# A change to a kernel

A Trainium2 kernel in raw Bass. Each change is traced through the code before it is run; then its result is given, and at the end why.

## The inputs

From the reference program:

~~~python
D_MODEL = 1024
BATCH = 1
SEQ = 1024
DEPTH = 1
CONV_WIDTH = D_MODEL // 2
CONV_K = 3
N_HEADS = 4
HEAD_DIM = D_MODEL // 16
V_DIM = 2 * HEAD_DIM
ATTN_WIDTH = N_HEADS * V_DIM
N_BRANCH = 2
D_FF = 4 * D_MODEL
Q_BLOCK = 128
EPS = 1e-6
IN_WIDTH = 3 * CONV_WIDTH + 3 * ATTN_WIDTH + N_BRANCH * D_MODEL
kernel_name = "hybrid_shortconv_diffattn_alibi_encoder"
_drawn_inputs = setup_inputs
def setup_inputs(seed: int = 0) -> dict:
    key = jax.random.key(seed)
    ks = jax.random.split(key, 12)
    f32 = jnp.float32
    n = lambda k, shp: jax.random.normal(k, shp, dtype=f32)
    return {
        "x": n(ks[0], (BATCH, SEQ, D_MODEL)),
        "w_in": n(ks[1], (DEPTH, D_MODEL, IN_WIDTH)) * D_MODEL ** -0.5,
        "b_gate": 0.01 * n(ks[2], (DEPTH, N_BRANCH, D_MODEL)),
        "conv_w": n(ks[3], (DEPTH, CONV_K, CONV_WIDTH)) * CONV_K ** -0.5,
        "w_conv_out": n(ks[4], (DEPTH, CONV_WIDTH, D_MODEL)) * CONV_WIDTH ** -0.5,
        "lambda_qk": 0.1 * n(ks[5], (DEPTH, 4, HEAD_DIM)),
        "subln_g": 1.0 + 0.02 * n(ks[6], (DEPTH, V_DIM)),
        "w_attn_out": n(ks[7], (DEPTH, ATTN_WIDTH, D_MODEL)) * ATTN_WIDTH ** -0.5,
        "w_o": n(ks[8], (DEPTH, D_MODEL, D_MODEL)) * D_MODEL ** -0.5,
        "norm_g": 1.0 + 0.02 * n(ks[9], (DEPTH, 4, D_MODEL)),
        "w_ff1": n(ks[10], (DEPTH, D_MODEL, D_FF)) * D_MODEL ** -0.5,
        "w_ff2": n(ks[11], (DEPTH, D_FF, D_MODEL)) * D_FF ** -0.5,
    }
def setup_inputs(seed=0):
    import zlib
    import numpy as np
    out = dict(_drawn_inputs(seed))
    spreads = {}
    factors = {'b_gate': 8.0, 'subln_g': 5.575}
    for name, (base, spread) in spreads.items():
        noise = np.random.default_rng([zlib.crc32(name.encode()), seed]).standard_normal(out[name].shape)
        drawn = base * np.exp(spread * noise) if base else spread * noise
        out[name] = __import__('jax').numpy.asarray(drawn.astype(out[name].dtype))
    for name, factor in factors.items():
        out[name] = (out[name] * factor).astype(out[name].dtype)
    return out
~~~

## The kernel

This version passes the check below. Parts that the changes do not touch are left out, as marked.

~~~python
from contextlib import ExitStack
import concourse.bass as bass
from concourse import mybir
ALU = mybir.AluOpType
ACT = mybir.ActivationFunctionType
F32 = mybir.dt.float32
F32R = mybir.dt.float32r
P = 128
D = 1024
S = 1024
KT = D // P
TT = S // P
HALF = 512
NH = S // HALF
CONV_K = 3
CT = D // 2 // P
HEADS = 4
HD = D // 16
QB = S // P
FF = 4 * D
FFC = 4
# ... lines 22 to 24 left out
SCALE = HD ** -0.5
SLOPES = [2.0 ** (-8.0 * (h + 1) / HEADS) for h in range(HEADS)]
RING = 2
PAR_G = 0
PAR_B = PAR_G + 4 * KT
PAR_C = PAR_B + 2 * KT
PAR_S = PAR_C + CONV_K * CT
NPAR = PAR_S + 1
COL_H, COL_B, COL_C = 0, CT * P, 2 * CT * P
COL_Q = 3 * CT * P
# ... lines 35 to 59 stand in the diff
          w_ff1, w_ff2, out):
    ctx = ExitStack()
    def sb(name, shape, dt=F32, scope=None):
        return (scope or ctx).enter_context(nc.sbuf_tensor(name, shape, dt))
    def sem(name):
        return ctx.enter_context(nc.semaphore(name))
    with ctx:
        act_hl = [sb("act_hi", [P, KT, S], F32R), sb("act_lo", [P, KT, S], F32R)]
        w_raw = [sb(f"w_raw{s}", [P, KT, P]) for s in range(RING)]
        w_hl = [[sb(f"w_hi{s}", [P, KT, P], F32R), sb(f"w_lo{s}", [P, KT, P], F32R)] for s in range(RING)]
# ... lines 70 to 79 stand in the diff
        weight2, eps, spare, maxima = small[:, 6:7], small[:, 7:8], small[:, 8:9], small[:, 10:12]
        dots, dot_exp, lam_diff = small[:, 12:14], small[:, 14:16], small[:, 16:17]
        with ExitStack() as scope:
            z = sb("z", [P, CT, S], scope=scope)
            o = sb("o", [P, HEADS, S], scope=scope)
            with ExitStack() as loop_scope:
                table = sb("alibi", [P, 2 * S - P], scope=loop_scope)
# ... lines 87 to 111 stand in the diff
        acc = sb("acc", [P, KT, S])
# ... lines 113 to 119 stand in the diff
        ost = [sb(f"ost{s}", [P, D]) for s in range(2)]
        psum = ctx.enter_context(nc.psum_tensor("psum", [P, 8, HALF], F32))
        SB, TBK = 2, 6
        gates = nc.dram_tensor("gates_scratch", [2, KT, P, S], F32, kind="Internal").ap()
        x_landed = [sem(f"x_landed{t}") for t in range(TT)]
        par_landed = sem("par_landed")
        setup = sem("setup")
        vec_setup = sem("vector_setup")
        par_t = sem("par_transposed")
# ... lines 129 to 135 stand in the diff
        xt_done = sem("x_transposed")
        u_hi = sem("u_hi")
        u_ready = sem("u_ready")
        w_landed = [sem(f"w_landed{s}") for s in range(RING)]
        w_hi = sem("w_hi_ready")
        w_split = sem("w_split")
        proj_done = sem("proj_done")
        qk_hi = sem("qk_hi")
        qk_ready = sem("qk_ready")
# ... lines 145 to 148 left out
        z_ready = sem("z_ready")
        bias_ready = sem("gate_bias_ready")
        gate_ready = sem("gate_ready")
        gate_stored = [sem(f"gate_stored{s}") for s in range(2)]
        tb_done = sem("tb_done")
        tb_hi = sem("tb_hi")
        tb_free = sem("tb_free")
        s_done = sem("scores_done")
        s_read = sem("scores_read")
        table_ready = sem("alibi_scaled")
        max_ready = sem("max_ready")
        exp_done = sem("exp_done")
        combine = sem("combine_steps")
        a_ready = sem("a_ready")
# ... lines 163 to 171 stand in the diff
        gate_landed = [sem(f"gate_landed{s}") for s in range(2)]
        br_done = sem("branches_done")
# ... lines 174 to 202 left out
        stored = [sem(f"stored{s}") for s in range(2)]
        x_tiles = x.rearrange("b (t p) d -> p (b t) d", p=P)
# ... lines 205 to 219 stand in the diff
                eng.wait_ge(semaphore, value)
# ... lines 221 to 259 stand in the diff
            sp.wait_ge(br_done, 4 * KT)
            for t in range(TT):
                sp.dma_start(x2[:, t], x_tiles[:, t]).then_inc(x2_landed, 16)
            with sp.Fori(0, CHUNKS) as i:
                for j in range(FFC):
                    load(i * FF_PANELS + (P_FF + j), j % RING,
                         (w_raw[j % RING][:], w1_t[:, :, bass.ds(i * (FFC * P) + j * P, P)]))
                for j in range(KT // 2):
                    slot = (FFC + j) % RING
# ... lines 269 to 277 left out
        def _(pool):
# ... lines 279 to 290 left out
            with pool.Fori(0, KT) as i:
                for h in range(NH):
                    pool.wait_ge(msq_ready, i * NH + (h + 1))
                    pool.wait_ge(msq_added, i * NH + (h + NH - 1))
                    nc.gpsimd.tensor_tensor(ssq[h][:], ssq[h][:], fsq[h][:], ALU.add).then_inc(msq_added, 1)
# ... lines 296 to 298 left out
        def _(pe):
            pe.sem_inc(m_ready, 2)
            pe.sem_inc(f_ready, 2)
            def product(bank, stat, moving, kts):
                terms = [(kt, a, b) for kt in kts for a, b in PASSES]
                for t, (kt, a, b) in enumerate(terms):
                    mm = nc.tensor.matmul(bank, stat(a, kt), moving(b, kt), start=(t == 0),
# ... lines 306 to 333 stand in the diff
                            pe.wait_ge(qk_ready, i * 4 + (3 + h))
                        elif kind == "h":
                            pe.wait_ge(vt_ready, i * 2 + (1 + h))
                        elif kind == "c":
# ... lines 338 to 367 stand in the diff
                            mm = nc.tensor.transpose(psum[:, TBK + k // 4, (k % 4) * P:(k % 4 + 1) * P],
                                                     src[:, k * P:(k + 1) * P], ident[:])
                        mm.then_inc(tb_done, 1)
                    elif kind == "AV":
# ... lines 372 to 393 stand in the diff
                    for h in range(NH):
                        for br in range(2):
                            pe.wait_ge(br_read, i * (4 * RING) + (4 * j + 2 * h + br + 1))
                            src = (z_hl, o_hl)[br]
                            product(psum[:, 2 * h + br], lambda a, kt: w_hl[j][a][:, CT * br + kt],
                                    lambda b, kt: src[b][:, kt, half_cols[h]], range(CT)).then_inc(br_done, 1)
            pe.wait_ge(br_read, 4 * KT + 4)
            pe.wait_ge(merged_ready, NH * KT)
            with pe.Fori(0, KT // RING) as i:
                for j in range(RING):
                    pe.wait_ge(w_split, i * RING + (P_WO + j + 1))
# ... lines 405 to 460 left out
            for t in range(TT):
                if t % 4 == 0:
                    pe.wait_ge(y_ready, KT * (t // 4 + 1))
                wait(pe, ost_ready[t % 2], 2 * (t // 2))
                for kt in range(KT):
                    mm = nc.tensor.transpose(psum[:, 2 * (t % 2) + kt // 4, (kt % 4) * P:(kt % 4 + 1) * P],
                                             m[:, kt, t * P:(t + 1) * P], ident[:])
# ... lines 468 to 473 stand in the diff
            def squares(n, src):
                wait(act, sq_summed, n - 1)
                nc.scalar.activation(fsq[n % 2][:], src, ACT.Square).then_inc(sq_ready, 1)
            act.wait_ge(dots_ready, 2)
# ... lines 478 to 511 stand in the diff
                                                 ).then_inc(h_ready, 1)
# ... lines 513 to 527 stand in the diff
                            nc.scalar.activation(e[c][:], e[c][:], ACT.Exp, scale=SCALE, bias=neg_max[:, c:c + 1],
                                                 accum_out=exp_sum[:, c:c + 1]).then_inc(exp_done, 1)
                    elif kind in ("VT", "T"):
# ... lines 531 to 561 stand in the diff
                    split_hi(i * RING + (P_BR + j + 1), (j + 1) % RING, i + (P_BR + j + 1) // RING)
            with act.Fori(0, KT // RING) as i:
                for j in range(RING):
                    for h in range(NH):
# ... lines 566 to 568 left out
                        nc.scalar.activation(fsq[h][:], psum[:, h], ACT.Square).then_inc(msq_ready, 1)
# ... lines 570 to 623 left out
        def _(dve):
            vec = nc.vector
            def lo_part(dst_hl, idx, src, semaphore, gain=None):
                hi, lo = dst_hl[0][idx].bitcast(F32), dst_hl[1][idx]
                if gain is None:
                    return vec.tensor_tensor(lo, src, hi, ALU.subtract).then_inc(semaphore, 1)
                return vec.scalar_tensor_tensor(out=lo, in0=src, scalar=gain, in1=hi, op0=ALU.mult,
                                                op1=ALU.subtract).then_inc(semaphore, 1)
            def split_lo(panel, slot):
                dve.wait_ge(w_hi, panel + 1)
                vec.tensor_tensor(w_hl[slot][1][:], w_raw[slot][:], w_hl[slot][0][:].bitcast(F32), ALU.subtract
                                  ).then_inc(w_split, 1)
            vec.memset(eps, EPS).then_inc(vec_setup, 1)
            dve.wait_ge(par_landed, 16 * 5)
            for c in range(2):
                wait(dve, dots_ready, c)
                vec.tensor_tensor_reduce(out=lq_junk[:], in0=lqk[:, 2 * c], in1=lqk[:, 2 * c + 1], scale=1.0,
                                         scalar=0.0, op0=ALU.mult, op1=ALU.add, accum_out=dots[:, c:c + 1]
                                         ).then_inc(dots_ready, 1)
# ... lines 643 to 655 stand in the diff
                dve.wait_ge(row_rstd, h + 1)
# ... lines 657 to 691 stand in the diff
                                    if tap == 0:
                                        dve.wait_ge(c_ready, i * 2 + 2)
                                        vec.tensor_scalar(one(z, i), win, wc, None, ALU.mult).then_inc(taps, 1)
                                    else:
                                        dve.wait_ge(taps, i * CONV_K + tap)
# ... lines 697 to 708 stand in the diff
                                              ).then_inc(table_ready, 1)
                        if n == 0:
                            dve.wait_ge(table_ready, i + 1)
                        dve.wait_ge(s_done, i * QB + (n + 1))
                        vec.memset(spare, 0.0)
                        start = S - P - P * n
                        for c in range(2):
                            ins = vec.tensor_tensor_reduce(
                                out=e[c][:], in0=psum[:, SB + 2 * c:SB + 2 * c + 2].rearrange("p b c -> p (b c)"),
                                in1=table[:, start:start + S], scale=1.0, scalar=-3.0e38, op0=ALU.add, op1=ALU.max,
                                accum_out=maxima[:, c:c + 1])
# ... lines 720 to 722 left out
                    elif kind == "C":
# ... lines 724 to 727 left out
                        vec.tensor_scalar(weight2, recip[:, 1:2], neg_lam, None, ALU.mult).then_inc(combine, 1)
                        dve.wait_ge(combine, blk * 3 + 2)
                        vec.tensor_scalar(e[1][:], e[1][:], weight2, None, ALU.mult).then_inc(combine, 1)
                        dve.wait_ge(combine, blk * 3 + 3)
                        vec.scalar_tensor_tensor(out=e[0][:], in0=e[0][:], scalar=recip[:, 0:1], in1=e[1][:],
                                                 op0=ALU.mult, op1=ALU.add).then_inc(a_ready, 1)
                    elif kind in ("VT", "T"):
                        dve.wait_ge(tb_hi, i * (QB + 1) + {"VT": 1, "T": 2 + n if n < 7 else 0}[kind])
                        if kind == "VT":
                            lo_part(v_hl, slice(None), tb_tiles, tb_free)
                        else:
                            lo_part(at_hl, (slice(None), slice(None), slice((n % 4) * P, (n % 4 + 1) * P)), tb_tiles,
                                    tb_free)
                    elif kind == "AV":
# ... lines 742 to 763 stand in the diff
                        n = NH * j + h
                        for br in range(2):
# ... lines 766 to 768 left out
                            vec.scalar_tensor_tensor(out=prod[br][:], in0=gate_in[h][:, br], scalar=1.0,
                                                     in1=psum[:, 2 * h + br], op0=ALU.add, op1=ALU.mult
# ... lines 771 to 873 left out
~~~

## The check

Each version is built for the chip and then run in the instruction-level simulator with its race detector on. The run must end, and the outputs must be finite and agree with the reference within bounds. A version can fail by a data race, a semaphore race, a deadlock, NaN or inf, wrong values, a read of memory that it has not written, or a refusal by the build. The simulator fills memory that was never written with NaN and refuses most reads of bytes that still belong to an earlier tile. The race detector takes semaphore waits and drains, with what follows from them, as order. Queue order serves between TensorE's matmuls and transposes, except in the row-tile case below; on another engine it does not order a compute instruction's write after an earlier compute instruction's read, whatever the distance. It also counts as data races, when nothing orders them, two engines on one PSUM bank and 32-partition quadrant, reads included; two matmuls from different row tiles of one tiling mode into one bank and quadrant; and two Pool instructions in which different Q7 cores both read or both write the same 16 partitions, the cores being counted from each operand's start partition. A wait on an engine's compute instruction covers its earlier compute instructions. Most reads of SBUF or PSUM bytes last written under another tensor's name are refused, padding included.

## Change 1, to the kernel above

~~~diff
--- before.py
+++ after.py
@@ -35,25 +35,35 @@
 COL_K = COL_Q + HEADS * P
 COL_V = COL_K + HEADS * P
 COL_G = COL_V + HEADS * P
-OPENING = [("q", 0), ("q", 1), ("k", 0), ("k", 1)]
-OPENING_WITH_TAIL = [("q", 0), ("C", 7), ("q", 1), ("T", 7), ("k", 0), ("AV", 1), ("k", 1)]
-REST = [("v", 0), ("v", 1), ("S", 0), ("M", 0), ("h", 0), ("C", 0), ("VT", 0), ("S", 1), ("h", 1), ("T", 0),
-        ("M", 1), ("c", 0), ("C", 1), ("S", 2), ("c", 1), ("T", 1), ("M", 2), ("b", 0), ("C", 2), ("S", 3),
-        ("b", 1), ("T", 2), ("M", 3), ("g", 0), ("C", 3), ("S", 4), ("g", 1), ("T", 3), ("M", 4), ("g", 2),
-        ("AV", 0), ("C", 4), ("S", 5), ("g", 3), ("T", 4), ("M", 5), ("g", 4), ("C", 5), ("S", 6), ("g", 5),
-        ("T", 5), ("M", 6), ("g", 6), ("C", 6), ("S", 7), ("g", 7), ("T", 6), ("M", 7)]
-TAIL = [("C", 7), ("T", 7), ("AV", 1)]
+TURN = [("q", 0), ("C", 7), ("q", 1), ("T", 7), ("k", 0), ("AV", 1), ("k", 1), ("v", 0), ("O", 1), ("v", 1),
+        ("S", 0), ("h", 0), ("VT", 0), ("M", 0), ("h", 1), ("C", 0), ("S", 1), ("c", 0), ("T", 0), ("M", 1),
+        ("c", 1), ("C", 1), ("S", 2), ("b", 0), ("T", 1), ("M", 2), ("b", 1), ("C", 2), ("S", 3), ("g", 0),
+        ("T", 2), ("M", 3), ("g", 1), ("C", 3), ("S", 4), ("T", 3), ("M", 4), ("g", 2), ("C", 4), ("AV", 0), ("S", 5),
+        ("T", 4), ("M", 5), ("g", 3), ("C", 5), ("O", 0), ("S", 6), ("T", 5), ("M", 6), ("C", 6), ("S", 7), ("T", 6),
+        ("M", 7)]
+FROM_LAST_HEAD = [("C", 7), ("T", 7), ("AV", 1), ("O", 1)]
+FIRST_TURN = [x for x in TURN if x not in FROM_LAST_HEAD]
+AFTER = [[("g", 0), ("C", 7), ("g", 1), ("T", 7), ("g", 2), ("AV", 1), ("ZS", 0), ("ZS", 1), ("g", 3), ("O", 1)],
+         [("ZS", 2), ("ZS", 3), ("g", 0), ("OS", 0), ("OS", 1), ("g", 1), ("OS", 2), ("OS", 3), ("g", 2), ("g", 3)]]
 PANELS = ["q", "k", "v", "h", "c", "b", "g"]
-HEAD_PANELS = 10
+GATE_PANELS = 2
+HEAD_PANELS = len(PANELS) - 1 + GATE_PANELS
 HEAD_UNITS = 2 * HEAD_PANELS
-TB_USES = 11
-TB = {("VT", 0): 0, ("AV", 0): 5, ("AV", 1): 10}
-TB.update({("T", t): 1 + t + (t > 3) for t in range(QB)})
+GATE_TURNS = 2 * KT // GATE_PANELS
+TB = {x: n for n, x in enumerate([x for x in FIRST_TURN if x[0] in ("VT", "T", "AV", "O")]
+                                 + [x for x in FROM_LAST_HEAD if x[0] != "C"])}
+TB_USES = len(TB)
 PASSES = ((0, 0), (0, 1), (1, 0))
-def unit_of(kind, n):
-    return 2 * PANELS.index(kind) + n
+def unit_of(i, kind, n, after=False):
+    if after:
+        return i * (2 * GATE_PANELS) + (2 * HEADS * (len(PANELS) - 1) + n)
+    return i * HEAD_UNITS + (2 * PANELS.index(kind) + n)
+def panel_of(i, kind, n, after=False, ahead=0):
+    per, first = (GATE_PANELS, HEADS * (len(PANELS) - 1)) if after else (HEAD_PANELS, PANELS.index(kind))
+    j = first + n // 2 + ahead
+    return i * per + j, j % RING, i * (per // RING) + j // RING
 def tb_use(i, kind, n):
-    return i * TB_USES + (TB[kind, n] - (TB_USES if (kind, n) in (("T", 7), ("AV", 1)) else 0))
+    return (i - ((kind, n) in FROM_LAST_HEAD)) * TB_USES + TB[kind, n]
 def one(ap, i):
     return ap[:, bass.ds(i, 1)].rearrange("p o c -> p (o c)")
 def build(nc, x, w_in, b_gate, conv_w, w_conv_out, lambda_qk, subln_g, w_attn_out, w_o, norm_g,
@@ -70,10 +80,11 @@
         ident = sb("ident", [P, P])
         ones = sb("ones", [P, P])
         par = sb("par", [P, NPAR + 2])
-        bhalf = sb("bhalf", [P, 2 * KT])
-        gate_bias = sb("gate_bias", [P, 4])
+        gate_bias = sb("gate_bias", [P, GATE_PANELS])
         stats = sb("stats", [P, 2 * TT])
         small = sb("small", [P, 20])
+        staging = [sb(f"staging{s}", [P, HALF]) for s in range(2)]
+        dev = sb("dev", [P, HALF])
         neg_lam = par[:, NPAR:NPAR + 1]
         sub_gain = par[:, NPAR + 1:NPAR + 2]
         neg_max, exp_sum, recip = small[:, 0:2], small[:, 2:4], small[:, 4:6]
@@ -87,25 +98,23 @@
                 inner = sb("inner", [P, S + 2], scope=loop_scope)
                 with ExitStack() as s1:
                     xn = sb("xn", [P, TT, D], scope=s1)
-                    xsq = sb("xsq", [P, D], scope=s1)
+                    xsq = [sb(f"xsq{s}", [P, D], scope=s1) for s in range(2)]
                     par_rows = sb("par_rows", [NPAR, P], scope=s1)
                     lqk = sb("lqk", [P, 4, HD], scope=s1)
                     lq_junk = sb("lq_junk", [P, HD], scope=s1)
                 with ExitStack() as s2:
-                    q_hl = [sb("q_hi", [P, S], F32R, s2), sb("q_lo", [P, S], F32R, s2)]
-                    k_hl = [sb("k_hi", [P, S], F32R, s2), sb("k_lo", [P, S], F32R, s2)]
-                    vt = sb("vt", [P, S], scope=s2)
+                    q_st = [sb(f"q_stack{c}", [P, S], F32R, s2) for c in range(2)]
+                    k_st = [sb(f"k_stack{c}", [P, S], F32R, s2) for c in range(2)]
+                    k_lo = sb("k_lo", [P, S], F32R, s2)
                     v_hl = [sb("v_hi", [P, TT, P], F32R, s2), sb("v_lo", [P, TT, P], F32R, s2)]
                     e = [sb(f"e{c}", [P, S], scope=s2) for c in range(2)]
+                    vt = e[1]
                     at_hl = [sb("at_hi", [P, TT, HALF], F32R, s2), sb("at_lo", [P, TT, HALF], F32R, s2)]
-                    gate_out = [sb(f"gate_out{s}", [P, HALF], scope=s2) for s in range(2)]
             with ExitStack() as s3:
                 z_hl = [sb("z_hi", [P, CT, S], F32R, s3), sb("z_lo", [P, CT, S], F32R, s3)]
                 o_hl = [sb("o_hi", [P, HEADS, S], F32R, s3), sb("o_lo", [P, HEADS, S], F32R, s3)]
                 gate_in = [sb(f"gate_in{s}", [P, 2, HALF], scope=s3) for s in range(2)]
                 prod = [sb(f"prod{s}", [P, HALF], scope=s3) for s in range(3)]
-                osq = [sb(f"osq{s}", [P, HALF], scope=s3) for s in range(2)]
-                odev = sb("odev", [P, HALF], scope=s3)
         m = sb("m", [P, KT, S])
         with ExitStack() as s4:
             x2 = sb("x2", [P, TT, D], scope=s4)
@@ -113,7 +122,6 @@
         relu = [sb(f"relu{s}", [P, HALF]) for s in range(2)]
         fsq = [sb(f"fsq{s}", [P, HALF]) for s in range(2)]
         ssq = [sb(f"ssq{s}", [P, HALF]) for s in range(2)]
-        dev = sb("dev", [P, HALF])
         rstd = sb("rstd", [P, HALF])
         with ExitStack() as s5:
             f_hl = [sb("f_hi", [P, FFC, S], F32R, s5), sb("f_lo", [P, FFC, S], F32R, s5)]
@@ -129,7 +137,7 @@
         par_ready = sem("par_ready")
         dots_ready = sem("lambda_dots_ready")
         dot_exp_ready = sem("lambda_exp_ready")
-        row_sums = sem("row_sums")
+        row_sums = [sem(f"row_sums{s}") for s in range(2)]
         row_dev = sem("row_deviations")
         row_rstd = sem("row_rstd")
         xn_ready = sem("x_normed")
@@ -163,9 +171,7 @@
         zhi_ready = sem("z_hi_ready")
         zlo_ready = sem("z_lo_ready")
         osq_ready = sem("o_squares_ready")
-        osum_done = sem("o_sums_done")
         odev_ready = sem("o_deviations_ready")
-        orstd_ready = sem("o_rstd_ready")
         o_scaled = sem("o_scaled")
         ohi_ready = sem("o_hi_ready")
         olo_ready = sem("o_lo_ready")
@@ -205,15 +211,17 @@
         out_tiles = out.rearrange("b (t p) d -> p (b t) d", p=P)
         w_in_t, w_co_t, w_ao_t, w_o_t, w1_t, w2_t = (
             w.rearrange("l (k p) n -> p (l k) n", p=P) for w in (w_in, w_conv_out, w_attn_out, w_o, w_ff1, w_ff2))
-        P_BR = HEADS * HEAD_PANELS
+        P_BR = HEADS * (len(PANELS) - 1) + 2 * KT
         P_WO = P_BR + KT
         P_FF = P_WO + KT
         FF_PANELS = FFC + KT // 2
         P_END = P_FF + CHUNKS * FF_PANELS
-        O_UNITS = HEADS * NH
+        GATE_UNITS = 2 * GATE_PANELS
         FF1_UNITS, FF2_UNITS = NH * FFC, NH * KT
         FF_UNITS = FF1_UNITS + FF2_UNITS
         tb_tiles = psum[:, TBK:TBK + 2].rearrange("p b (k c) -> p (b k) c", c=P)
+        own = [slice(c * HD, (c + 1) * HD) for c in range(2)]
+        other = [own[1], own[0]]
         half_cols = [slice(h * HALF, (h + 1) * HALF) for h in range(NH)]
         def wait(eng, semaphore, value):
             if not isinstance(value, int) or value > 0:
@@ -221,39 +229,44 @@
         block = ctx.enter_context(nc.Block())
         @block.sync
         def _(sp):
-            for t in range(TT):
-                sp.dma_start(xn[:, t], x_tiles[:, t]).then_inc(x_landed[t], 16)
-                if t == 0:
-                    for src, a, b in ((norm_g, PAR_G, PAR_B), (b_gate, PAR_B, PAR_C), (conv_w, PAR_C, PAR_S)):
-                        sp.dma_start(par_rows[a:b, :], src.rearrange("l n (k c) -> (l n k) c", c=P)
-                                     ).then_inc(par_landed, 16)
-                    sp.dma_start(par_rows[PAR_S:NPAR, :], subln_g).then_inc(par_landed, 16)
-                    sp.dma_start(lqk[:].rearrange("p n c -> p (n c)"),
-                                 lambda_qk.rearrange("l n c -> l (n c)").to_broadcast([P, 4 * HD])
-                                 ).then_inc(par_landed, 16)
             def load(panel, slot, *pairs):
                 wait(sp, w_split, panel - (RING - 1))
                 for dst, src in pairs:
                     sp.dma_start(dst, src).then_inc(w_landed[slot], 32 // len(pairs))
-            def head_panels(i):
-                columns = [(COL_Q, 1), (COL_K, 1), (COL_V, 1), (COL_H, 1), (COL_C, 1), (COL_B, 1)]
-                columns += [(COL_G + g * P, 4) for g in range(4)]
-                for j, (col, stride) in enumerate(columns):
-                    load(i * HEAD_PANELS + j, j % RING,
-                         (w_raw[j % RING][:], w_in_t.rearrange("p k (b c) -> p k b c", c=P)
-                          [:, :, bass.ds(i * stride + col // P, 1)].rearrange("p k b c -> p k (b c)")))
-            head_panels(0)
+            def w_in_panel(panel, slot, column):
+                load(panel, slot, (w_raw[slot][:], w_in_t.rearrange("p k (b c) -> p k b c", c=P)
+                                   [:, :, bass.ds(column, 1)].rearrange("p k b c -> p k (b c)")))
+            def head_panels(i, js):
+                columns = [i + col // P for col in (COL_Q, COL_K, COL_V, COL_H, COL_C, COL_B)]
+                columns += [i * GATE_PANELS + (COL_G // P + g) for g in range(GATE_PANELS)]
+                for j in js:
+                    w_in_panel(i * HEAD_PANELS + j, j % RING, columns[j])
+            for h in range(NH):
+                for t in range(h * TT // NH, (h + 1) * TT // NH):
+                    sp.dma_start(xn[:, t], x_tiles[:, t]).then_inc(x_landed[t], 16)
+                head_panels(0, [h])
+            head_panels(0, range(NH, HEAD_PANELS))
             with sp.Fori(1, HEADS) as i:
-                head_panels(i)
-            with sp.Fori(0, KT // RING) as i:
+                head_panels(i, range(HEAD_PANELS))
+            with sp.Fori(HEADS, GATE_TURNS) as i:
+                for g in range(GATE_PANELS):
+                    w_in_panel(i * GATE_PANELS + (P_BR - 2 * KT + g), g % RING, i * GATE_PANELS + (COL_G // P + g))
+            def branch_panels(i):
                 for j in range(RING):
                     cols = bass.ds(i * (RING * P) + j * P, P)
                     load(i * RING + (P_BR + j), j, (w_raw[j][:, 0:CT], w_co_t[:, :, cols]),
                          (w_raw[j][:, CT:KT], w_ao_t[:, :, cols]))
                     for h in range(NH):
+                        if isinstance(i, int):
+                            sp.wait_ge(gate_stored[h], 16 * (KT + i * RING + j + 1))
                         sp.wait_ge(br_read, i * (4 * RING) + 4 * j + 2 * h + 2)
                         sp.dma_start(gate_in[h][:], gates[:, bass.ds(i * RING + j, 1), :, half_cols[h]]
                                      .rearrange("b o p c -> p (b o) c")).then_inc(gate_landed[h], 16)
+            branch_panels(0)
+            for h in range(NH):
+                sp.wait_ge(gate_stored[h], 16 * 2 * KT)
+            with sp.Fori(1, KT // RING) as i:
+                branch_panels(i)
             with sp.Fori(0, KT // RING) as i:
                 for j in range(RING):
                     load(i * RING + (P_WO + j), j, (w_raw[j][:], w_o_t[:, :, bass.ds(i * (RING * P) + j * P, P)]))
@@ -306,28 +319,26 @@
                                           stop=(t == len(terms) - 1))
                 return mm
             pe.wait_ge(par_landed, 16 * 5)
-            pe.wait_ge(setup, 5)
+            pe.wait_ge(setup, 3)
             nc.tensor.transpose(psum[:, 7, 0:NPAR], par_rows[:], ident[0:NPAR, 0:NPAR]).then_inc(par_t, 1)
-            for h in range(NH):
+            def turn_x(h):
                 pe.wait_ge(xn_ready, (h + 1) * (TT // NH))
                 for kt in range(KT):
                     n = h * KT + kt
                     wait(pe, u_ready, n - 3)
                     for t in range(4):
-                        mm = nc.tensor.transpose(psum[:, n % 4, t * P:(t + 1) * P],
+                        mm = nc.tensor.transpose(psum[:, SB + n % 4, t * P:(t + 1) * P],
                                                  xn[:, 4 * h + t, kt * P:(kt + 1) * P], ident[:])
                     mm.then_inc(xt_done, 1)
-            pe.wait_ge(u_ready, NH * KT)
-            def walk(i, steps):
+            def walk(i, steps, after=False):
                 for kind, n in steps:
                     if kind in PANELS:
-                        u = unit_of(kind, n)
-                        j, h = u // 2, u % 2
-                        slot = j % RING
+                        h = n % NH
+                        panel, slot, _ = panel_of(i, kind, n, after)
                         if h == 0:
-                            pe.wait_ge(w_split, i * HEAD_PANELS + (j + 1))
+                            pe.wait_ge(w_split, panel + 1)
                         if kind == "q":
-                            wait(pe, gate_ready, i * 8 - (1 - h))
+                            wait(pe, gate_ready, i * GATE_UNITS - (1 - h))
                         elif kind == "k":
                             pe.wait_ge(qk_ready, i * 4 + (1 + h))
                         elif kind == "v":
@@ -338,30 +349,32 @@
                             pe.wait_ge(h_ready, i * 2 + (1 + h))
                         elif kind == "b":
                             pe.wait_ge(c_ready, i * 2 + (1 + h))
-                        elif n < 2:
+                        elif n < 2 and not after:
                             pe.wait_ge(z_ready, i * 2 + (1 + h))
                         else:
-                            pe.wait_ge(gate_ready, i * 8 + (n - 1))
+                            pe.wait_ge(gate_ready, i * GATE_UNITS + (n - 1))
                         product(psum[:, h], lambda a, kt: w_hl[slot][a][:, kt],
                                 lambda b, kt: act_hl[b][:, kt, half_cols[h]], range(KT)).then_inc(proj_done, 1)
                     elif kind == "S":
                         if n == 0:
                             pe.wait_ge(qk_ready, i * 4 + 4)
                         wait(pe, s_read, i * QB + n)
-                        for a, b in PASSES:
+                        for c in range(2):
                             for half in range(NH):
-                                for c in range(2):
-                                    rows = slice(c * HD, (c + 1) * HD)
-                                    mm = nc.tensor.matmul(psum[:, SB + 2 * c + half],
-                                                          q_hl[a][rows, n * P:(n + 1) * P],
-                                                          k_hl[b][rows, half_cols[half]],
-                                                          start=((a, b) == PASSES[0]), stop=((a, b) == PASSES[-1]))
+                                nc.tensor.matmul(psum[:, SB + 2 * c + half], q_st[c][:, n * P:(n + 1) * P],
+                                                 k_st[c][:, half_cols[half]], start=True, stop=False)
+                        for half in range(NH):
+                            for c in range(2):
+                                mm = nc.tensor.matmul(psum[:, SB + 2 * c + half], q_st[c][own[c], n * P:(n + 1) * P],
+                                                      k_lo[own[c], half_cols[half]], start=False, stop=True)
                         mm.then_inc(s_done, 1)
                     elif kind in ("VT", "T"):
                         if kind == "VT":
                             pe.wait_ge(vt_ready, i * 2 + 2)
                         else:
                             pe.wait_ge(a_ready, i * QB + (n + 1 if n < 7 else 0))
+                        if (kind, n) == ("T", 4):
+                            pe.wait_ge(osq_ready, i * 2 + 1)
                         wait(pe, tb_free, tb_use(i, kind, n))
                         src = vt if kind == "VT" else e[0]
                         for k in range(TT):
@@ -372,22 +385,28 @@
                         pe.wait_ge(tb_free, tb_use(i, kind, n))
                         product(psum[:, TBK], lambda a, kt: v_hl[a][:, kt], lambda b, kt: at_hl[b][:, kt],
                                 range(TT)).then_inc(tb_done, 1)
-            walk(0, OPENING + REST)
+                    elif kind == "O":
+                        pe.wait_ge(osq_ready, i * 2 - n + 1)
+                        pe.wait_ge(tb_free, tb_use(i, kind, n))
+                        nc.tensor.matmul(psum[:, TBK], ones[:], dev[:], start=True, stop=True).then_inc(tb_done, 1)
+            turn_x(0)
+            pe.wait_ge(u_ready, KT)
+            walk(0, FIRST_TURN[:1])
+            turn_x(1)
+            pe.wait_ge(u_ready, NH * KT)
+            walk(0, FIRST_TURN[1:])
             with pe.Fori(1, HEADS) as i:
-                walk(i, OPENING_WITH_TAIL + REST)
-            walk(HEADS, TAIL)
-            for s in range(2):
-                pe.wait_ge(gate_stored[s], 16 * 4 * HEADS)
+                walk(i, TURN)
+            walk(HEADS, AFTER[0], True)
+            pe.wait_ge(s_read, HEADS * QB)
             pe.wait_ge(tb_free, HEADS * TB_USES)
             pe.sem_inc(br_read, 4)
-            for n in range(O_UNITS):
-                pe.wait_ge(osq_ready, n + 1)
-                wait(pe, odev_ready, n - 1)
-                nc.tensor.matmul(psum[:, TBK + n % 2], ones[:], osq[n % 2][:], start=True, stop=True
-                                 ).then_inc(osum_done, 1)
-            pe.wait_ge(gate_ready, 8 * HEADS)
+            walk(HEADS + 1, AFTER[1], True)
+            with pe.Fori(HEADS + len(AFTER), GATE_TURNS) as i:
+                walk(i, [("g", n) for n in range(GATE_UNITS)], True)
+            pe.wait_ge(gate_ready, GATE_TURNS * GATE_UNITS)
             pe.wait_ge(zlo_ready, CT)
-            pe.wait_ge(olo_ready, O_UNITS)
+            pe.wait_ge(olo_ready, HEADS)
             with pe.Fori(0, KT // RING) as i:
                 for j in range(RING):
                     pe.wait_ge(w_split, i * RING + (P_BR + j + 1))
@@ -468,6 +487,11 @@
                 mm.then_inc(yt_done, 1)
         @block.scalar
         def _(act):
+            for src, a, b in ((norm_g, PAR_G, PAR_B), (b_gate, PAR_B, PAR_C), (conv_w, PAR_C, PAR_S)):
+                act.dma_start(par_rows[a:b, :], src.rearrange("l n (k c) -> (l n k) c", c=P)).then_inc(par_landed, 16)
+            act.dma_start(par_rows[PAR_S:NPAR, :], subln_g).then_inc(par_landed, 16)
+            act.dma_start(lqk[:].rearrange("p n c -> p (n c)"),
+                          lambda_qk.rearrange("l n c -> l (n c)").to_broadcast([P, 4 * HD])).then_inc(par_landed, 16)
             def split_hi(panel, slot, turns):
                 act.wait_ge(w_landed[slot], turns * 32 + 32)
                 nc.scalar.activation(w_hl[slot][0][:], w_raw[slot][:], ACT.Copy).then_inc(w_hi, 1)
@@ -478,34 +502,41 @@
             nc.scalar.activation(dot_exp, dots, ACT.Exp).then_inc(dot_exp_ready, 1)
             act.wait_ge(vec_setup, 1)
             for h in range(NH):
-                for t in range(4 * h, 4 * h + 4):
+                for t in range(4 * h, 4 * h + 4, 2):
                     act.wait_ge(x_landed[t], 16)
-                    wait(act, row_sums, t)
-                    nc.scalar.activation(xsq[:], xn[:, t], ACT.Square, accum_out=stats[:, t:t + 1]
-                                         ).then_inc(row_sums, 1)
-                act.wait_ge(row_sums, 4 * h + 4)
+                    wait(act, row_sums[0], t // 2)
+                    nc.scalar.activation(xsq[0][:], xn[:, t], ACT.Square, accum_out=stats[:, t:t + 1]
+                                         ).then_inc(row_sums[0], 1)
+                for s in range(2):
+                    act.wait_ge(row_sums[s], 2 * h + 2)
                 nc.scalar.activation(stats[:, TT + 4 * h:TT + 4 * h + 4], stats[:, 4 * h:4 * h + 4], ACT.Sqrt,
                                      bias=eps, scale=1.0 / D).then_inc(row_dev, 1)
-            act.wait_ge(par_ready, 1)
-            for h in range(NH):
+                if h == 0:
+                    split_hi(0, 0, 0)
+                    act.wait_ge(par_ready, 1)
                 for kt in range(KT):
                     n = h * KT + kt
                     act.wait_ge(xt_done, n + 1)
-                    nc.scalar.activation(act_hl[0][:, kt, half_cols[h]], psum[:, n % 4], ACT.Copy,
+                    nc.scalar.activation(act_hl[0][:, kt, half_cols[h]], psum[:, SB + n % 4], ACT.Copy,
                                          scale=par[:, PAR_G + kt:PAR_G + kt + 1]).then_inc(u_hi, 1)
             nc.scalar.preload_act_table(ACT.Exp)
-            split_hi(0, 0, 0)
-            def walk(i, steps):
+            def walk(i, steps, after=False):
                 for kind, n in steps:
                     if kind in PANELS:
-                        u = unit_of(kind, n)
-                        j, h = u // 2, u % 2
+                        h = n % NH
                         if kind not in "cb" or h == 0:
-                            act.wait_ge(proj_done, i * HEAD_UNITS + (u + 1))
-                        if kind in "qk":
-                            nc.scalar.activation((q_hl if kind == "q" else k_hl)[0][:, half_cols[h]], psum[:, h],
-                                                 ACT.Copy).then_inc(qk_hi, 1)
+                            act.wait_ge(proj_done, unit_of(i, kind, n, after) + 1)
+                        if kind == "q":
+                            for c in range(2):
+                                ins = nc.scalar.activation(q_st[c][own[c], half_cols[h]], psum[own[c], h], ACT.Copy)
+                            ins.then_inc(qk_hi, 1)
+                        elif kind == "k":
+                            for c in range(2):
+                                for rows in (own[c], other[c]):
+                                    ins = nc.scalar.activation(k_st[c][rows, half_cols[h]], psum[own[c], h], ACT.Copy)
+                            ins.then_inc(qk_hi, 1)
                         elif kind == "v":
+                            wait(act, a_ready, i * QB)
                             nc.scalar.activation(vt[:, half_cols[h]], psum[:, h], ACT.Copy).then_inc(vt_ready, 1)
                         elif kind == "h":
                             nc.scalar.activation(inner[:, 1 + h * HALF:1 + (h + 1) * HALF], psum[:, h], ACT.Copy
@@ -513,15 +544,14 @@
                         elif kind == "g":
                             if n == 0:
                                 act.wait_ge(bias_ready, i + 1)
-                            wait(act, gate_stored[h], i * 64 + 16 * (n // 2))
-                            nc.scalar.activation(gate_out[h][:], psum[:, h], ACT.Tanh, scale=0.5,
+                            wait(act, gate_stored[h], i * (16 * GATE_PANELS) + 16 * (n // 2))
+                            nc.scalar.activation(staging[h][:], psum[:, h], ACT.Tanh, scale=0.5,
                                                  bias=gate_bias[:, n // 2:n // 2 + 1]).then_inc(gate_ready, 1)
-                            act.wait_ge(gate_ready, i * 8 + (n + 1))
-                            act.dma_start(one(gates.rearrange("b k p s -> p (b k) s"), i * 4 + n // 2)[:, half_cols[h]],
-                                          gate_out[h][:]).then_inc(gate_stored[h], 16)
+                            act.wait_ge(gate_ready, i * GATE_UNITS + (n + 1))
+                            act.dma_start(one(gates.rearrange("b k p s -> p (b k) s"), i * GATE_PANELS + n // 2)
+                                          [:, half_cols[h]], staging[h][:]).then_inc(gate_stored[h], 16)
                         if h == 0:
-                            split_hi(i * HEAD_PANELS + (j + 1), (j + 1) % RING,
-                                     i * (HEAD_PANELS // RING) + (j + 1) // RING)
+                            split_hi(*panel_of(i, kind, n, after, 1))
                     elif kind == "M":
                         act.wait_ge(max_ready, i * QB + (n + 1))
                         for c in range(2):
@@ -531,31 +561,31 @@
                         act.wait_ge(tb_done, tb_use(i, kind, n) + 1)
                         dst = v_hl[0][:] if kind == "VT" else at_hl[0][:, :, (n % 4) * P:(n % 4 + 1) * P]
                         nc.scalar.activation(dst, tb_tiles, ACT.Copy).then_inc(tb_hi, 1)
-            walk(0, OPENING + REST)
+                    elif kind == "AV":
+                        wait(act, o_scaled, i * 2 - n)
+                        act.wait_ge(tb_done, tb_use(i, kind, n) + 1)
+                        nc.scalar.activation(dev[:], psum[:, TBK], ACT.Square).then_inc(osq_ready, 1)
+                    elif kind == "O":
+                        act.wait_ge(tb_done, tb_use(i, kind, n) + 1)
+                        nc.scalar.activation(dev[:], psum[:, TBK], ACT.Sqrt, bias=eps, scale=1.0 / (2 * HD)
+                                             ).then_inc(odev_ready, 1)
+                    elif kind == "ZS":
+                        act.wait_ge(z_ready, NH * HEADS)
+                        act.wait_ge(s_read, QB * HEADS)
+                        nc.scalar.activation(z_hl[0][:, n], z[:, n], ACT.Copy).then_inc(zhi_ready, 1)
+                    elif kind == "OS":
+                        act.wait_ge(tb_free, HEADS * TB_USES)
+                        act.wait_ge(o_scaled, 2 * n + 2)
+                        nc.scalar.activation(o_hl[0][:, n], o[:, n], ACT.Copy).then_inc(ohi_ready, 1)
+            walk(0, FIRST_TURN)
             with act.Fori(1, HEADS) as i:
-                walk(i, OPENING_WITH_TAIL + REST)
-            walk(HEADS, TAIL)
-            act.wait_ge(tb_free, HEADS * TB_USES)
-            for s in range(2):
-                act.wait_ge(gate_stored[s], 16 * 4 * HEADS)
-            for ct in range(CT):
-                nc.scalar.activation(z_hl[0][:, ct], z[:, ct], ACT.Copy).then_inc(zhi_ready, 1)
+                walk(i, TURN)
+            for n, steps in enumerate(AFTER):
+                walk(HEADS + n, steps, True)
+            nc.scalar.preload_act_table(ACT.Tanh)
+            with act.Fori(HEADS + len(AFTER), GATE_TURNS) as i:
+                walk(i, [("g", n) for n in range(GATE_UNITS)], True)
             nc.scalar.preload_act_table(ACT.Sqrt)
-            def o_square(n):
-                wait(act, osum_done, n - 1)
-                nc.scalar.activation(osq[n % 2][:], o[:, n // NH, half_cols[n % NH]], ACT.Square
-                                     ).then_inc(osq_ready, 1)
-            o_square(0)
-            for n in range(O_UNITS):
-                if n + 1 < O_UNITS:
-                    o_square(n + 1)
-                act.wait_ge(osum_done, n + 1)
-                wait(act, orstd_ready, n)
-                nc.scalar.activation(odev[:], psum[:, TBK + n % 2], ACT.Sqrt, bias=eps, scale=1.0 / (2 * HD)
-                                     ).then_inc(odev_ready, 1)
-                act.wait_ge(o_scaled, n + 1)
-                nc.scalar.activation(o_hl[0][:, n // NH, half_cols[n % NH]], o[:, n // NH, half_cols[n % NH]],
-                                     ACT.Copy).then_inc(ohi_ready, 1)
             with act.Fori(0, KT // RING) as i:
                 for j in range(RING):
                     act.wait_ge(br_done, i * (4 * RING) + (4 * j + 1))
@@ -643,13 +673,23 @@
             dve.wait_ge(par_t, 1)
             vec.tensor_copy(par[:, 0:NPAR], psum[:, 7, 0:NPAR]).then_inc(par_ready, 1)
             dve.wait_ge(par_ready, 1)
-            vec.tensor_scalar(bhalf[:], par[:, PAR_B:PAR_C], 0.5, None, ALU.mult).then_inc(vec_setup, 1)
             vec.tensor_scalar(sub_gain, par[:, PAR_S:NPAR], 1.0 - LAM_INIT, None, ALU.mult).then_inc(vec_setup, 1)
+            dve.wait_ge(setup, 5)
+            vec.scalar_tensor_tensor(out=table[:], in0=table[:], scalar=-1.0, in1=table[:], op0=ALU.mult,
+                                     op1=ALU.min).then_inc(vec_setup, 1)
+            dve.wait_ge(vec_setup, 3)
+            vec.tensor_scalar(table[:], table[:], SLOPES[0] / SCALE, None, ALU.mult).then_inc(table_ready, 1)
             dve.wait_ge(dot_exp_ready, 1)
             vec.tensor_tensor(lam_diff, dot_exp[:, 1:2], dot_exp[:, 0:1], ALU.subtract).then_inc(vec_setup, 1)
             dve.wait_ge(vec_setup, 4)
             vec.tensor_scalar(neg_lam, lam_diff, -LAM_INIT, None, ALU.add).then_inc(vec_setup, 1)
             for h in range(NH):
+                for t in range(4 * h + 1, 4 * h + 4, 2):
+                    dve.wait_ge(x_landed[t], 16)
+                    wait(dve, row_sums[1], t // 2)
+                    vec.tensor_tensor_reduce(out=xsq[1][:], in0=xn[:, t], in1=xn[:, t], scale=1.0, scalar=0.0,
+                                             op0=ALU.mult, op1=ALU.add, accum_out=stats[:, t:t + 1]
+                                             ).then_inc(row_sums[1], 1)
                 dve.wait_ge(row_dev, h + 1)
                 cols = slice(TT + 4 * h, TT + 4 * h + 4)
                 vec.reciprocal(stats[:, cols], stats[:, cols]).then_inc(row_rstd, 1)
@@ -657,35 +697,32 @@
                 for t in range(4 * h, 4 * h + 4):
                     vec.tensor_scalar(xn[:, t], xn[:, t], stats[:, TT + t:TT + t + 1], None, ALU.mult
                                       ).then_inc(xn_ready, 1)
-            dve.wait_ge(setup, 5)
-            vec.scalar_tensor_tensor(out=table[:], in0=table[:], scalar=-1.0, in1=table[:], op0=ALU.mult,
-                                     op1=ALU.min).then_inc(vec_setup, 1)
-            dve.wait_ge(vec_setup, 6)
-            vec.tensor_scalar(table[:], table[:], SLOPES[0] / SCALE, None, ALU.mult).then_inc(table_ready, 1)
-            for h in range(NH):
+                if h == 0:
+                    split_lo(0, 0)
                 for kt in range(KT):
                     n = h * KT + kt
                     dve.wait_ge(u_hi, n + 1)
-                    lo_part(act_hl, (slice(None), kt, half_cols[h]), psum[:, n % 4], u_ready,
+                    lo_part(act_hl, (slice(None), kt, half_cols[h]), psum[:, SB + n % 4], u_ready,
                             par[:, PAR_G + kt:PAR_G + kt + 1])
-            split_lo(0, 0)
-            def walk(i, steps):
+            def walk(i, steps, after=False):
                 for kind, n in steps:
                     if kind in PANELS:
-                        u = unit_of(kind, n)
-                        j, h = u // 2, u % 2
+                        h = n % NH
+                        u = unit_of(i, kind, n, after)
                         cols = half_cols[h]
                         if kind in "qk":
-                            dve.wait_ge(qk_hi, i * 4 + (u + 1))
-                            lo_part(q_hl if kind == "q" else k_hl, (slice(None), cols), psum[:, h], qk_ready)
+                            dve.wait_ge(qk_hi, i * 4 + (2 * "qk".index(kind) + h + 1))
+                            for c in range(2):
+                                hi = (q_st if kind == "q" else k_st)[c][own[c], cols].bitcast(F32)
+                                lo = q_st[c][other[c], cols] if kind == "q" else k_lo[own[c], cols]
+                                ins = vec.tensor_tensor(lo, psum[own[c], h], hi, ALU.subtract)
+                            ins.then_inc(qk_ready, 1)
                         elif kind == "c":
-                            dve.wait_ge(proj_done, i * HEAD_UNITS + (u + 1))
+                            dve.wait_ge(proj_done, u + 1)
                             dve.wait_ge(h_ready, i * 2 + (h + 1))
                             span = inner[:, 1 + h * HALF:1 + (h + 1) * HALF]
                             vec.tensor_tensor(span, psum[:, h], span, ALU.mult).then_inc(c_ready, 1)
-                            if h == 0:
-                                vec.tensor_copy(gate_bias[:], bhalf[:, bass.ds(i * 4, 4)]).then_inc(bias_ready, 1)
-                            else:
+                            if h == 1:
                                 for tap in range(CONV_K):
                                     wc = par[:, bass.ds(i + (PAR_C + tap * CT), 1)]
                                     win = inner[:, tap:tap + S]
@@ -697,12 +734,16 @@
                                         vec.scalar_tensor_tensor(out=one(z, i), in0=win, scalar=wc, in1=one(z, i),
                                                                  op0=ALU.mult, op1=ALU.add).then_inc(taps, 1)
                         elif kind == "b":
-                            dve.wait_ge(proj_done, i * HEAD_UNITS + (u + 1))
+                            dve.wait_ge(proj_done, u + 1)
                             dve.wait_ge(taps, i * CONV_K + CONV_K)
                             vec.tensor_tensor(one(z, i)[:, cols], psum[:, h], one(z, i)[:, cols], ALU.mult
                                               ).then_inc(z_ready, 1)
+                        if (kind, n) == (("g", 0) if after else ("c", 0)):
+                            wait(dve, gate_ready, i * GATE_UNITS)
+                            vec.tensor_scalar(gate_bias[:], par[:, bass.ds(i * GATE_PANELS + PAR_B, GATE_PANELS)], 0.5,
+                                              None, ALU.mult).then_inc(bias_ready, 1)
                         if h == 0:
-                            split_lo(i * HEAD_PANELS + (j + 1), (j + 1) % RING)
+                            split_lo(*panel_of(i, kind, n, after, 1)[:2])
                     elif kind == "M":
                         if n == 0 and not isinstance(i, int):
                             vec.tensor_scalar(table[:], table[:], SLOPES[1] / SLOPES[0], None, ALU.mult
@@ -742,22 +783,27 @@
                         dve.wait_ge(tb_done, tb_use(i, kind, n) + 1)
                         vec.tensor_scalar(one(o, i - n)[:, half_cols[n]], psum[:, TBK], 1.0, None, ALU.mult
                                           ).then_inc(tb_free, 1)
-            walk(0, OPENING + REST)
+                    elif kind == "O":
+                        k = i * 2 - n
+                        dve.wait_ge(odev_ready, k + 1)
+                        vec.reciprocal(dev[:], dev[:]).then_inc(tb_free, 1)
+                        dve.wait_ge(tb_free, tb_use(i, kind, n) + 1)
+                        span = one(o, i - n)[:, half_cols[n]]
+                        vec.scalar_tensor_tensor(out=span, in0=span, scalar=sub_gain, in1=dev[:], op0=ALU.mult,
+                                                 op1=ALU.mult).then_inc(o_scaled, 1)
+                    elif kind == "ZS":
+                        dve.wait_ge(zhi_ready, n + 1)
+                        lo_part(z_hl, (slice(None), n), z[:, n], zlo_ready)
+                    elif kind == "OS":
+                        dve.wait_ge(ohi_ready, n + 1)
+                        lo_part(o_hl, (slice(None), n), o[:, n], olo_ready)
+            walk(0, FIRST_TURN)
             with dve.Fori(1, HEADS) as i:
-                walk(i, OPENING_WITH_TAIL + REST)
-            walk(HEADS, TAIL)
-            for ct in range(CT):
-                dve.wait_ge(zhi_ready, ct + 1)
-                lo_part(z_hl, (slice(None), ct), z[:, ct], zlo_ready)
-            for n in range(O_UNITS):
-                span = o[:, n // NH, half_cols[n % NH]]
-                dve.wait_ge(odev_ready, n + 1)
-                vec.reciprocal(prod[0][:], odev[:]).then_inc(orstd_ready, 1)
-                dve.wait_ge(orstd_ready, n + 1)
-                vec.scalar_tensor_tensor(out=span, in0=span, scalar=sub_gain, in1=prod[0][:], op0=ALU.mult,
-                                         op1=ALU.mult).then_inc(o_scaled, 1)
-                dve.wait_ge(ohi_ready, n + 1)
-                lo_part(o_hl, (slice(None), n // NH, half_cols[n % NH]), span, olo_ready)
+                walk(i, TURN)
+            for n, steps in enumerate(AFTER):
+                walk(HEADS + n, steps, True)
+            with dve.Fori(HEADS + len(AFTER), GATE_TURNS) as i:
+                walk(i, [("g", n) for n in range(GATE_UNITS)], True)
             with dve.Fori(0, KT // RING) as i:
                 for j in range(RING):
                     for h in range(NH):
~~~

### Trace

1. The diff in order.
- Schedule tables: `OPENING`/`REST`/`TAIL` become `TURN`, `FIRST_TURN`, `AFTER`. Gates per head fall to 2 panels, and new `unit_of`, `panel_of`, `TB` number them.
- SBUF: `bhalf` and `vt` go, and `vt` becomes `e[1]`. `q_hl`/`k_hl` become `q_st`, `k_st`, `k_lo`. `staging` and `dev` move to the base.
- Semaphores: `row_sums` is a pair; `osum_done` and `orstd_ready` go.
- SP: panels load between x tiles, a gate loop runs over turns 4 to 7, and `branch_panels` waits on `gate_stored`.
- PE: `setup` wait is 3, `turn_x` uses banks 2 to 5, "S" uses stacked operands, and a new "O" step uses bank 6.
- ACT: takes the parameter DMAs, half the row sums, "AV" Square, "O" Sqrt, "ZS", "OS".
- DVE: table work moves earlier, plus half the row sums, the gate bias, "O", "ZS", "OS".

2. Space. The base is 65536+8192+16384 (act_hl, w_raw, w_hl), 1024 (ident, ones), 252+8+64+80, staging 4096, dev 2048 = 97684. The loop phase adds z and o 32768, table 7680, inner 4104, and s2: 8192+8192+4096+8192+8192+32768 = 69632. The total is 211868 against about 208 KiB. The s3 phase is 97684+32768+32768+32768+8192+6144 = 210324. The FF phase is 97684+32768 (m)+32768 (acc)+14336+32768 = 210324. All fit, the loop phase with about 900 bytes to spare.

3. Panels. `P_BR` = 4*6+16 = 40. A head has 8 panels. Turn 4 gate: `panel_of(4,"g",0,True)` gives j=24, panel 4*2+24 = 32, slot 0, turns 4+12 = 16, matching panel 32 as the seventeenth use of slot 0. Turn 7, n=2, ahead 1: j=26, panel 40 = `P_BR`, turns 20. SP loads `i*2+24+g`, 32 for i=4. Units: 4*4+48 = 64 = 4*16. These agree.

4. Opening. Does q0 before `turn_x(1)` hang? PE needs `w_split` 1. DVE runs `split_lo(0, 0)` after the first four `xn_ready`, and ACT runs `split_hi(0, 0, 0)` after the first `row_dev`. SP queues panel 0 after four x tiles, with no wait. Half 0 of `act_hl` is complete at `u_ready` 8. Bank 0 is untouched by banks 2 to 5. It proceeds. `q_st` lies over `xn`, but ACT writes it only after `xt_done` 16, past every xn read. The DVE xsq[1] writes are covered by `row_sums[1]`.

5. `vec_setup`: eps 1, sub_gain 2, table 3, lam_diff 4, neg_lam 5. The waits on 3 and 4 match. No wait names 5, but `wait(dve, row_sums[1], 1)` at t=3 waits on a later DVE instruction and so covers neg_lam. `setup` 3 must cover ident; the Pool lines are left out, so this is not judged.

6. Does `vt = e[1]` collide? ACT "v" waits `a_ready` at i*8, the combine that last reads `e[1]`. DVE "M" 0 rewrites `e[1]` after "VT" on DVE, which waited `tb_hi`, itself after `tb_done` of the transposes. Ordered.

7. Scores. Own rows of `q_st[c]` hold q_hi, the other rows q_lo, and `k_st[c]` holds k_hi twice. The K=128 product gives hi*hi + lo*hi, then `q_st[c][own[c]]` with `k_lo[own[c]]` adds hi*lo. Three terms, as before. The 64-row matmuls of c=0 go to banks 2 and 3, those of c=1 to 4 and 5, so two row tiles of one mode never share a bank. DVE reads PSUM and SBUF at the same rows and writes at a start of 0 or 64.

8. Transposing banks. TB: VT 0, T0..T3 1..4, AV0 5, T4 6, O0 7, T5 8, T6 9, T7 10, AV1 11, O1 12; 13 uses. `tb_free` is raised by VT, T, AV and by the reciprocal of O, 13 per head. `tb_hi` stays 9 per head. Counts close.

9. "AV" now has two consumers of bank 6. PE's product ends with `tb_done`. ACT:
`wait(act, o_scaled, i * 2 - n)`, `act.wait_ge(tb_done, tb_use(i, kind, n) + 1)`, `nc.scalar.activation(dev[:], psum[:, TBK], ACT.Square)`.
DVE: `dve.wait_ge(tb_done, tb_use(i, kind, n) + 1)`, then `vec.tensor_scalar(one(o, i - n)[:, half_cols[n]], psum[:, TBK], ...)`.
For i=0, n=0, both waits are `tb_done` >= 6. Both read all 128 partitions of bank 6. Is there any edge between them?

10. ACT to DVE: DVE would need a wait on `osq_ready` or on a later ACT instruction before its AV. Its preceding step is ("C", 4), whose semaphores `exp_done` (M 4) and `combine` come from before ACT's AV. No edge. DVE to ACT: ACT would need `tb_free` 6 or a later DVE result. `o_scaled` at i=0 is skipped, and at i=2, n=0 it is 4, from an O step earlier than this AV. No edge. PE guards only the next writer: T4 waits `osq_ready` and `tb_free`. The two reads are therefore unordered.

11. The Trainium skill's PSUM page states that ScalarE and VectorE on one bank and quadrant collide, read with read included, and that both can return wrong data. The check counts this as a data race. By contrast, "q" and "k" make DVE wait on `qk_hi` after ACT's read.

12. Remaining places. `dev` goes Square, `osq_ready`, PE O, `tb_done`, Sqrt, `odev_ready`, reciprocal, `tb_free`, scale, `o_scaled`: ordered. Gate stores wait 16*(2i+n//2), every earlier store of that half. Branch 0 waits 16*9 for chunk 8, correct. `z_lo` chunks 0 and 1 overlie `v_hl`, but DVE wrote them after waiting AV1's `tb_done`.

13. Weighing. Sizes, counts and aliases close; the `setup` value rests on unseen lines. The one fault is the unordered ACT and DVE reads of bank 6 at ("AV", 0) of the first head, repeated at every AV. No wait orders them on any schedule, so a race report is expected at the first AV, before any output.

Verdict before the run: it fails with a data race (chance of passing: 5 in 100).

### Result

The version failed with a data race.

~~~text
PsumBankConflict: PSUM bank conflict (core 0): DVE READ(psum) and the earlier Activation READ(psum) both use PSUM bank 6, partitions 0-31, and nothing orders them: the earlier instruction is Activation instruction #75 and engine DVE is only synchronized with Activation instructions through #74.
Prior Instruction I-3304 : ACT Activation wait:S[tb_done]>=6 out=[dt.float32@dev_set:[[512, 128], [1, 512]]] in=[dt.float32@psum_set+3072:[[4096, 128], [1, 512]], 0, 1, 0] func=ActivationFunctionType.Square  update:S[o_squares_ready]++1
Current Instruction I-4395 : DVE TensorScalarPtr wait:S[tb_done]>=6 out=[dt.float32@o_set:[[4096, 128], [1, 512]]] in=[dt.float32@psum_set+3072:[[4096, 128], [1, 512]], 1] op0=AluOpType.mult reverse0=False op1=AluOpType.bypass reverse1=False apply_transpose=False is_tensor_scalar_addr=False is_scalar_tensor_tensor=False is_tensor_tensor_scan=False negate_second_output=False  update:S[tb_free]++1
~~~

## Trying a fix

Step 10 found it. The message's Activation Square I-3304 and DVE I-4395, both waiting `tb_done` >= 6, read bank 6 unordered; DVE knows Activation only through #74, the Square being #75. DVE must wait for this Square's `osq_ready` count, `i * 2 - n + 1`; one branch serves every AV.

~~~diff
--- before.py
+++ after.py
@@ -781,5 +781,5 @@
                                     tb_free)
                     elif kind == "AV":
-                        dve.wait_ge(tb_done, tb_use(i, kind, n) + 1)
+                        dve.wait_ge(osq_ready, i * 2 - n + 1)
                         vec.tensor_scalar(one(o, i - n)[:, half_cols[n]], psum[:, TBK], 1.0, None, ALU.mult
                                           ).then_inc(tb_free, 1)
~~~

The Square itself waits for `tb_done`, so waiting for `osq_ready` gives DVE both the finished product and the end of the other read. The next Square waits for `o_scaled`, raised after this wait, so the count is safe. No cycle appears: the Square needs only the preceding O step and PE. No space changes. The risk is a second fault hidden behind this one, in the left-out `setup` lines or the late aliases. Chance of passing: 80 in 100.

The patched version passed the check.

The pass confirms that the wait orders the two reads of bank 6 within the check; the patched version was not run on a chip. It cures the fault and gives up the overlap of ACT's and DVE's reads. The try's "DVE must wait" is too strong: as step 10 saw, the order could also run the other way, with ACT's Square waiting for the `tb_free` count that DVE's read raises; that was not run. The AV's `tb_free` now follows the Square, so the `osq_ready` wait at `("T", 4)`, kept here, is redundant and could go.

## Why change 1 failed

The rule that decides is the check's: two engines on one PSUM bank and quadrant need an order between them, reads included. The Trainium skill's PSUM page gives the same rule for the chip, where overlapping ScalarE and VectorE reads raise `PSUM_COLLISION` and mostly return wrong data; how far these two overlap was not run. Before the change DVE alone read the AV result, and ACT squared `o` in SBUF.

The trace in hindsight. Steps 9 and 10 decided it.

Step 12 is false where it says "`z_lo` chunks 0 and 1 overlie `v_hl`". Counted from the start of `table`, `z_lo` covers bytes 16384 to 32768 and `v_hl` starts at about 7680+4104+8192+8192+4096 = 32264. Chunks 0 and 1 lie over `q_st` and `k_st`; only chunk 3 reaches `v_hl`.

Step 5 left the `setup` wait of 3 to unseen Pool lines. The patched version keeps that wait and passed, so within the check it closes. The same pass bears out what the trace found of space, scores, panels and gate stores, within the check only.

To carry over. When a change puts a second engine on a PSUM bank and quadrant, even only to read, look for an order between the two engines' accesses, by one wait or a chain of waits: a shared wait on the producer and a guard on the next writer do not keep ScalarE and VectorE apart on one bank and quadrant.
